# A change to a kernel

A Trainium2 kernel in raw Bass. Each change is traced through the code before it is run; then its result is given, and at the end why.

## The inputs

From the reference program:

~~~python
D_MODEL = 1024
BATCH = 1
SEQ = 512
DEPTH = 2
D_NSA = 512
D_LRU = 512
D_CONV = 512
D_MIX = D_NSA + D_LRU + D_CONV
HEAD_DIM = 64
N_HEADS = D_NSA // HEAD_DIM
N_KV = 2
N_REP = N_HEADS // N_KV
KV_W = N_KV * HEAD_DIM
L_CMP = 32
S_CMP = 16
CMP_HIDDEN = 256
L_SLC = 64
K_SEL = 16
WINDOW = 512
Q_BLOCK = 128
N_BRANCH = 3
ROPE_THETA = 10000.0
LRU_BLOCKS = 8
LRU_BLOCK_W = D_LRU // LRU_BLOCKS
LRU_CONV = 4
LRU_C = 8.0
CONV_K = 31
EPS = 1e-6
NEG = -1e30
FORCE = 1e4
COL_SIZES = (D_NSA, KV_W, KV_W, KV_W, KV_W, KV_W, KV_W, N_HEADS * N_BRANCH,
             D_NSA, D_LRU, D_LRU, D_CONV, D_CONV, D_CONV)
N_IN = D_NSA * 2 + KV_W * 6 + N_HEADS * N_BRANCH + D_LRU * 2 + D_CONV * 3
GRID_W = 64
MEM_LEN = 256
NEG_2 = -1e30
A_HEADS = 8
A_KV_HEADS = 2
B_HEADS = 8
B_KV_HEADS = 2
B_WINDOW = 128
C_HEADS = 8
C_Q_RANK = 256
C_KV_RANK = 128
C_NOPE = 64
C_ROPE = 32
C_V = 64
D_HEADS = 8
D_WIN_R = 8
D_WIN_C = 16
X_HEADS = 4
X_HEAD_DIM = 128
IN_AB = sum(AB_SIZES)
def setup_inputs(seed=0):
    out = dict(first_inputs(seed))
    for name, value in second_inputs(seed + 1).items():
        if name != "x":
            out[name + "_2"] = value
    return out
def setup_inputs(seed=0):
    import zlib
    import numpy as np
    out = dict(_drawn_inputs(seed))
    spreads = {}
    factors = {'norm_g': 3.485,
     'b_gate': 8.0,
     'cmp_pos': 8.0,
     'lru_b_a': 8.0,
     'lru_b_i': 8.0,
     'conv_dw_b': 3.587,
     'conv_ln_g': 6.511,
     'conv_ln_b': 7.163,
     'g_mix_2': 3.475,
     'g_qa_2': 8.0,
     'g_ka_2': 8.0,
     'sink_b_2': 64.0,
     'g_cq_2': 8.0,
     'g_ckv_2': 8.0,
     'rpb_d_2': 6.407,
     'g_xq_2': 7.287,
     'g_mem_2': 4.42}
    for name, (base, spread) in spreads.items():
        noise = np.random.default_rng([zlib.crc32(name.encode()), seed]).standard_normal(out[name].shape)
        drawn = base * np.exp(spread * noise) if base else spread * noise
        out[name] = __import__('jax').numpy.asarray(drawn.astype(out[name].dtype))
    for name, factor in factors.items():
        out[name] = (out[name] * factor).astype(out[name].dtype)
    return out
~~~

## The kernel

This version passes the check below. Parts that the changes do not touch are left out, as marked.

~~~python
from contextlib import ExitStack
import numpy as np
import concourse.bass as bass
from concourse import mybir
F32 = mybir.dt.float32
F32R = mybir.dt.float32r
I32 = mybir.dt.int32
ALU = mybir.AluOpType
ACT = mybir.ActivationFunctionType
AX = mybir.AxisListType
P = 128
T = 512
NT = T // P
D = 1024
DC = D // P
LAYERS = 2
HD = 64
N_CMP = 31
CMP_PAD = 32
L_CMP = 32
S_CMP = 16
CONV_K = 31
LRU_K = 4
FF = 2816
FC = FF // P
FH = FC // 2
MEM = 256
EPS = 1e-6
NEG = -1e30
GRID = 64
CUT = 4
SLOT = CUT * P
RAW_RING = 7
SPLIT_RING = 4
TURN_LAG = 2
VALUE_LAG = 3
OUT_LAG = 7
E_RING = 6
PT_RING = 4
SCORE_BANKS = 3
SUMS = 24
COLS = dict(zip(
    ("q", "k_c", "v_c", "k_s", "v_s", "k_w", "v_w", "g", "z_nsa", "u_lru", "z_lru", "glu_a", "glu_b", "z_conv"),
    np.cumsum([0, 512, 128, 128, 128, 128, 128, 128, 24, 512, 512, 512, 512, 512]).tolist()))
HEAD_KINDS = ("q", "z_nsa", "qn", "qr")
class Strip:
    def __init__(self, part, kind, idx, weight, layer, col, chunks, operand, width=P, cols=T, twice=False, stat=None):
        self.part, self.kind, self.idx, self.weight, self.layer = part, kind, idx, weight, layer
        self.col, self.width, self.chunks, self.operand, self.cols = col, width, chunks, operand, cols
        self.twice, self.stat = twice, stat
        self.whole = kind in ("cmp1", "cmp2")
        self.columns = np.arange(col, col + width)
        if kind in HEAD_KINDS:
            first = col - P * idx + HD * idx
            self.columns = np.concatenate([np.arange(first, first + HD), np.arange(first + 4 * HD, first + 5 * HD)])
class Piece:
    def __init__(self, at, k, m, w, strip):
        self.at, self.k, self.m, self.w, self.strip = at, k, m, w, strip
        self.whole = strip.whole
        self.pool = not self.whole and not (strip.part[0] in ("XK", "XV") and k)
def plan():
    strips = []
    def add(*a, **k):
        strips.append(Strip(*a, **k))
    for l in range(LAYERS):
# ... lines 66 to 71 left out
        for kind, *i in b:
            if kind == "c":
                add(("B", l), "cmp1", tuple(i), "cmp_w1", (l, i[0]), P * i[1], 16, ("cmp", l, i[0]), cols=2 * N_CMP)
            elif kind == "d":
                add(("B", l), "cmp2", i[0], "cmp_w2", (l, i[0]), 0, 2, ("hid", l, i[0]), width=HD, cols=2 * N_CMP, twice=True)
            else:
                add(("B", l), kind, i[0], "w_in", l, COLS[kind] + P * i[0], DC, ("h1", l))
# ... lines 79 to 82 left out
    for l in range(LAYERS):
# ... lines 84 to 92 left out
        else:
            for c in range(2):
                add(("DN", 0), "cq", c, "w_in_cd_2", 0, P * c, DC, ("h2", l))
            add(("DN", 0), "ckv", 0, "w_in_cd_2", 0, 256, DC, ("h2", l))
            add(("DN", 0), "krope", 0, "w_in_cd_2", 0, 320, DC, ("h2", l), width=96)
            for half in range(2):
                for kind, col in (("qd", 416), ("kd", 928), ("vd", 1440)):
                    for c in range(2):
                        add(("DN", half), kind, c, "w_in_cd_2", 0, col + P * (2 * half + c), DC, ("h2", l))
            for half in range(2):
                for i in range(4):
                    add(("C", half), "uq", i, "w_uq_2", 0, 96 * (4 * half + i), 2, ("cq",), width=96)
                    add(("C", half), "ukv", i, "w_ukv_2", 0, P * (4 * half + i), 1, ("ckv",))
            for c in range(DC):
# ... lines 107 to 123 left out
    at, pieces = 0, []
    for n, s in enumerate(strips):
        s.n, s.pieces = n, []
        s.out = 2 * s.width if s.twice else s.width
        for k in range(0, s.chunks, CUT):
            m = min(CUT, s.chunks - k)
            s.pieces.append(len(pieces))
            pieces.append(Piece(at, k, m, s.out, s))
            at += P * m * s.out
    return strips, pieces, at
def part_range(strips, part):
    ns = [s.n for s in strips if s.part == part]
    return range(ns[0], ns[-1] + 1)
PARAMS = []
# ... lines 138 to 144 left out
PARAM_AT = {}
# ... lines 146 to 149 left out
N_PARAM = _at
CONSTS = [("ident", P), ("ones", P), ("halves", P), ("rot", P), ("causal", T), ("cmp_mask", NT * CMP_PAD), ("cmp_any", 1), ("inv_freq", 1)]
EXTRA = [("rotc", P), ("band", 384), ("cos2d", T), ("sin2d", T), ("cos1d", T), ("sin1d", T), ("cosc", T), ("sinc", T),
         ("colmask", GRID)]
CONST_AT, EXTRA_AT = {}, {}
N_CONST = N_EXTRA = 0
# ... lines 156 to 161 left out
def build(nc, stream, x_in, mem_in, pos_in, par_in, const_in, extra_in, lruw_in, bias_in, out, counts):
    STRIPS, PIECES, _ = plan()
    new = {}
    first_pass = counts is None
    with ExitStack() as ctx:
        def sb(name, shape, dt=F32):
            return ctx.enter_context(nc.sbuf_tensor(name, shape, dt))
        sems = {}
        def sem(topic):
            if topic not in sems:
                sems[topic] = ctx.enter_context(nc.semaphore("s_" + topic))
            return sems[topic]
        def mark(topic, key=None, by=1):
            seen = new.setdefault(topic, {})
            seen["#"] = seen.get("#", 0) + by
            assert key is None or key not in seen, (topic, key)
            if key is not None:
                seen[key] = seen["#"]
            return sem(topic), by
        def after(topic, key=None):
            if key is None:
                return sem(topic), new[topic]["#"]
            if first_pass:
                return sem(topic), 1
            return sem(topic), counts[topic][key]
# ... lines 187 to 208 left out
        PAD = CONV_K - 1
        CONV_W = 4 * (PAD + T)
# ... lines 211 to 213 left out
        TEMP = 11 * T
        temp = sb("temp", [P, TEMP])
        def tmp(i, n=T):
            return temp[:, i * T:i * T + n]
        bank = [ctx.enter_context(nc.psum_tensor(f"bank{i}", [P, T], F32)) for i in range(8)]
        def C(name):
            a, w = CONST_AT[name]
            return consts[:, a:a + w]
        def PR(name, l=0, i=0, w=1):
            a, _ = PARAM_AT[(name, l)]
            return par[:, a + i:a + i + w]
# ... lines 225 to 245 left out
        def whole_operand(name, k):
            return cmpf[:, 62 * k:62 * k + 62] if name[0] == "cmp" else hid[:, k, :]
        kc_hi, kc_lo = (t[:, 8, 0:2 * CMP_PAD].rearrange("p (g n) -> p g n", g=2) for t in (side_hi, side_lo))
        def tiles(part):
            kind = part[0]
            out = []
            def qk(hi, lo, chunk, rows, cols):
                return hi[rows, chunk, cols], lo[rows, chunk, cols]
# ... lines 254 to 276 left out
            elif kind in ("A2", "B2", "C2", "D2"):
                half = part[1]
                heads = range(8) if kind in ("A2", "B2") else range(4)
                for j in range(len(heads) // 2):
                    for i in range(NT):
                        for r in range(2):
# ... lines 283 to 307 left out
                            out.append(dict(q=q, k=k, nk=nk, mask=mask, scale=scale, sink=sink, gate=None, pv=pv,
                                            size=2, pos=r, width=HD, y=ybuf[:, yc, qs], chunks=[yc]))
            else:
                for pair in range(2):
                    for i in range(NT):
                        for r in range(2):
# ... lines 314 to 316 left out
                            k = qk(side_hi, side_lo, 4 + pair, slice(0, P), slice(MEM * r, MEM * r + MEM))
                            out.append(dict(q=q, k=k, nk=MEM, mask=None, scale=P ** -0.5, sink=None, gate=None,
                                            pv=[(vx[:, h, b, :], P) for b in range(MEM // P)], size=2, pos=r, width=P,
                                            y=ybuf[:, 2 * pair:2 * pair + 2, qs], chunks=[2 * pair, 2 * pair + 1]))
            return out
# ... lines 322 to 327 left out
        def extra(name):
            a = {"rotc": 0, "band": P, "colmask": P + 384}[name]
            return extra_sb[:, a:a + EXTRA_AT[name][1]]
# ... lines 331 to 345 left out
        E = [tmp(i) for i in range(E_RING)]
        PT = [tmp(E_RING + i) for i in range(PT_RING)]
# ... lines 348 to 350 left out
        def col(i):
            return small[:, i:i + 1]
# ... lines 353 to 366 left out
        UNITS = []
        for s in STRIPS:
            s.units = []
            for u in rope_units(s):
                s.units.append(len(UNITS))
                UNITS.append(u)
        PROGRAM = [("tables",)]
        for l in range(LAYERS):
            PROGRAM += [("norm", ("h1", l), "norm_g", l), ("strips", ("A", l)), ("strips", ("B", l)), ("end",),
                        ("attend", ("NSA", l)), ("split", ("mix", l), (7,)), ("strips", ("PW", l))]
            if l == 1:
                PROGRAM += [("tables2", "2d")]
# ... lines 379 to 401 left out
        FACTOR = {}
        for l in range(LAYERS):
            FACTOR.update({("A", l): ("h1", l), ("AB", 0) if l == 0 else ("DN", 0): ("h2", l), ("XK", l): ("mem", l),
                           ("XQ", l): ("h3", l), ("FF", l, 0): ("h4", l)})
        SOURCE = {}
        for s in STRIPS:
            if s.stat is not None:
                SOURCE.setdefault(s.stat, {})[s.idx] = s.n
        LAST_USE = {("h2", 0): part_range(STRIPS, ("OUT", 1))[-1], ("h1", 1): part_range(STRIPS, ("OUT", 0))[-1],
                    ("h2", 1): part_range(STRIPS, ("FF", 0, 1))[-1]}
        for l in range(LAYERS):
            LAST_USE[("h3", l)] = part_range(STRIPS, ("OUT2", l))[-1]
            LAST_USE[("h4", l)] = part_range(STRIPS, ("XO", l))[-1]
        DEFER = {PROGRAM[i][1] for i in range(len(PROGRAM) - 1) if PROGRAM[i][0] == "strips" and PROGRAM[i + 1][0] == "norm"
                 and PROGRAM[i][1][0] in ("OUT", "XO", "DOWN")}
        BEFORE_ATTENTION = {PROGRAM[i][1] for i in range(len(PROGRAM) - 1) if PROGRAM[i][0] == "strips" and PROGRAM[i + 1][0] == "end"
                            and PROGRAM[i][1][0] != "PW"}
        FOLLOWS = {}
        for i, step in enumerate(PROGRAM):
            if step[0] == "attend":
                FOLLOWS[step[1]] = next(part_range(STRIPS, st[1])[0] for st in PROGRAM[i:] if st[0] == "strips")
        TURNS = [s.n for s in STRIPS if s.kind in ("v_s", "v_w", "v", "vd", "ukv", "xv")]
        for i, n in enumerate(TURNS):
            STRIPS[n].turn = i
        ATT, Y_GROUP, at_tile, at_group = {}, {}, 0, 0
        for step in PROGRAM:
            if step[0] == "attend":
                ts = tiles(step[1])
                family = {"NSA": ("mix", step[1][1]), "X2": ("mix3", step[1][1]), "A2": ("mix2", 0), "B2": ("mix2", 0)}.get(step[1][0], ("mix2", 1))
                for t in ts:
                    t["a"], t["g"] = at_tile, at_group
                    t["first"], t["last"] = t["pos"] == 0, t["pos"] == t["size"] - 1
                    at_tile += 1
                    at_group += t["last"]
                    for c in t["chunks"]:
                        Y_GROUP[family, c] = t["g"]
                ATT[step[1]] = ts
        ENDS = 0
        for i, step in enumerate(PROGRAM):
            if step[0] == "end":
                PROGRAM[i] = ("end", ENDS)
                ENDS += 1
        def split_topic(p):
            return "weights_split_pool" if PIECES[p].pool else "weights_split"
        SLOT_OF, BEFORE_IN_SLOT, used = {}, {}, [None] * SPLIT_RING
        for p, q in enumerate(PIECES):
            if not q.whole:
                SLOT_OF[p] = len(SLOT_OF) % SPLIT_RING
                BEFORE_IN_SLOT[p] = used[SLOT_OF[p]]
                used[SLOT_OF[p]] = p
        def last_of(n):
            return STRIPS[min(n, len(STRIPS) - 1)].pieces[-1]
        def XV(h):
            return temp[:, (6 * T + MEM * h):(6 * T + MEM * h + MEM)]
        def mixed(name, k):
            return ybuf[:, mixed_chunk(name, k), :]
        def mixed_chunk(name, k):
            if name[0] == "mix":
                return (4, 0, 8)[k // 4] + k % 4
            return (k + 4) % 8 if name == ("mix2", 1) else k
        def extras(part):
            ex = {}
            def at(i, *stage):
                ex.setdefault(i, []).append(stage)
            kind = part[0]
            if kind == "NSA":
                l = part[1]
                at(8, "ln_sum", l)
                at(10, "ln_mean", l)
                at(12, "ln_spread", l)
                for c in range(4):
                    at(14 + c, "ln_centre", l, c)
                    at(44 + c, "ln_scale", l, c)
                    at(96 + c // 2, "ln_silu", l, c)
                    at(98 + c // 2, "ln_split", l, c)
                    at(66 + c, "split", ("mix", l), c)
                at(35, "ln_var", l)
                at(37, "ln_factor", l)
                at(41, "ln_spread_factor", l)
                for j in range(3):
                    at(24 * (j + 1) + 10, "split", ("mix", l), 4 + j)
            elif kind == "B2":
                for k in range(4):
                    at(4 + k, "split", ("mix2", 0), k)
                for j in range(3):
                    at(8 * (j + 1) + 8, "split", ("mix2", 0), 4 + j)
            elif part == ("C2", 1):
                for k in range(6):
                    at(2 + k, "split", ("mix2", 1), k)
                at(16, "split", ("mix2", 1), 6)
            elif kind == "X2":
                for k in range(2):
                    at(16 + k, "split", ("mix3", part[1]), k)
            return ex
        LN_MEAN, LN_V, LN_R, LN_T = small[:, 76:80], small[:, 64:68], small[:, 68:72], small[:, 72:76]
        def sums_of(name):
            m, f = name[0] == "mem", name[0] == "first"
            a = 64 + 12 * (m or f)
            n = (MEM if m else T) // P
            if f:
                buf, total = [u_conv[:, 0, PAD:], u_conv[:, 1, PAD:]], u_conv[:, 2, PAD:]
            else:
                buf, total = (mem_sq, mem_sq_sum) if m else (sq, sq_sum)
            return (buf, total, n, 4 * (m or f),
                    small[:, a:a + n], small[:, a + 4:a + 4 + n], small[:, a + 8:a + 8 + n])
        def turn_src(s):
            if s.kind == "v_s" or s.kind == "v":
                return vraw[0], (0, 1)
            if s.kind == "v_w":
                return vraw[1], (2, 3)
            if s.kind == "vd":
                return vraw[s.idx], (2 * s.idx, 2 * s.idx + 1)
            if s.kind == "ukv":
                return vraw4[:, s.idx, :], (None, s.idx)
            return XV(s.idx), None
        def HN(n):
            s = STRIPS[n]
            return raws[n % 4] if s.kind in ("qn", "kn") else LAT(s.kind, s.idx)
        def head_sums(n):
            k = STRIPS[n].kind
            w = 2 if k in ("qn", "kn") else 1
            a = 88 + 24 * (n % 2)
            return (w, {"cq": 256, "ckv": P}.get(k, HD)) + tuple(small[:, a + 8 * i:a + 8 * i + NT * w] for i in range(3))
        def first_strip(name):
            return next(s.n for s in STRIPS if s.operand == name)
        def ends_norm(s):
            return s.kind in ("qn", "kn", "ckv") or s.kind == "cq" and s.idx == 1
        def LAT(kind, c):
            return ybuf[:, c if kind == "cq" else 2, :]
        def NM(a):
            return col(16 + a % E_RING)
        def sums(t):
            at = 136 + t["size"] * (t["g"] % (SUMS // t["size"]))
            return small[:, at:at + t["size"]], small[:, at + SUMS:at + SUMS + t["size"]]
        def MX(a):
            return col(40 + a % E_RING)
        def score_bank(t):
            return bank[1 + t["a"] % SCORE_BANKS][:, 0:t["nk"]]
        def direct(s):
            if s.kind in ("qd", "xq"):
                c = s.idx
                return side_hi[:, c, :], side_lo[:, c, :]
            if s.kind == "kd":
                return side_hi[:, 4 + s.idx, :], side_lo[:, 4 + s.idx, :]
            c, a = 4 + s.idx // 2, MEM * (s.idx % 2)
            return side_hi[:, c, a:a + MEM], side_lo[:, c, a:a + MEM]
        def cmp_strip(l, kv, c):
            return next(s.n for s in STRIPS if s.part == ("B", l) and s.kind == "cmp1" and s.idx == (kv, c))
        sp8n = small[:, 56:64]
        def stages(n, rng, *after_strip):
            for i, stage in enumerate(after_strip):
                if n - 1 - i >= rng[0]:
                    stage(n - 1 - i)
        def flush(rng, *after_strip):
            for n in range(rng[-1] + 1, rng[-1] + 1 + len(after_strip)):
                for i, stage in enumerate(after_strip):
                    if rng[0] <= n - 1 - i <= rng[-1]:
                        stage(n - 1 - i)
        block = ctx.enter_context(nc.Block())
        @block.sync
        def _(sp):
            sp.dma_start(par[:, :], par_in).then_inc(*mark("par_in", 0, 16))
            def load(p):
                q = PIECES[p]
                at, m, w = q.at, q.m, q.w
                if p >= RAW_RING:
                    last = p - RAW_RING
                    sp.wait_ge(*after("weights_used" if PIECES[last].whole else split_topic(last), last))
                sp.dma_start(w_raw[:, p % RAW_RING, 0:m * w], stream[at:at + P * m * w].rearrange("(p f) -> p f", p=P)
                             ).then_inc(*mark(f"weights_in{p % RAW_RING}", p, 16))
# ... lines 572 to 578 left out
            sp.dma_start(ybuf[:, 1, :].bitcast(I32), pos_in.partition_broadcast(P)).then_inc(*mark("pos_in", 0, 16))
            for p in range(STRIPS[2].pieces[0], len(PIECES)):
                load(p)
            for c in range(DC):
# ... lines 583 to 586 left out
        def _(pe):
            def three(dst, w, m, start, stop):
                pe.matmul(dst, w[0], m[0], start=start, stop=False)
                pe.matmul(dst, w[0], m[1], start=False, stop=False)
                return pe.matmul(dst, w[1], m[0], start=False, stop=stop)
            def factor_sum(name):
                _, total, nt, at, _, _, _ = sums_of(name)
                if name == ("h1", 0):
                    pe.wait_ge(*after("const_in", 0))
                pe.wait_ge(*after("squares_added", (name, DC - 1)))
                for i in range(nt):
                    ins = pe.matmul(bank[7][:, at + i:at + i + 1], total[:, P * i:P * i + P], C("ones")[:, 0:1], start=True, stop=True)
                ins.then_inc(*mark("token_sums", name))
                if name == ("h2", 0):
                    factor_sum(("first", 0))
            def factor_spread(name):
                _, _, nt, _, _, r, _ = sums_of(name)
                pe.wait_ge(*after("factor", name))
                for i in range(nt):
                    ins = pe.matmul(bank[7][:, P * i:P * i + P], r[:, i:i + 1].to_broadcast([P, P]), ident, start=True, stop=True)
                ins.then_inc(*mark("factor_spread", name))
                if name == ("h2", 0):
                    r = sums_of(("first", 0))[5]
                    for i in range(nt):
                        ins = pe.matmul(bank[5][:, P * i:P * i + P], r[:, i:i + 1].to_broadcast([P, P]), ident, start=True, stop=True)
                    ins.then_inc(*mark("first_spread", 0))
            def strip(n, fresh, between):
                s = STRIPS[n]
                if n >= 2:
                    pe.wait_ge(*after("strip_taken", n - 2))
                dst = bank[n % 2][0:s.out, 0:s.cols]
                for p in s.pieces:
                    k0, m, w = PIECES[p].k, PIECES[p].m, PIECES[p].w
# ... lines 620 to 623 left out
                    for k in range(k0, k0 + m):
# ... lines 625 to 633 left out
                        if s.whole:
                            ins = pe.matmul(dst, w_raw[:, p % RAW_RING, cols], whole_operand(s.operand, k), start=(k == 0), stop=(k == s.chunks - 1))
                        else:
                            j = SLOT_OF[p]
                            ins = three(dst, (w_hi[:, j, cols], w_lo[:, j, cols]), operand(s.operand, k), k == 0, k == s.chunks - 1)
                    ins.then_inc(*mark("weights_used", p))
            def side(n):
                s = STRIPS[n]
                if ends_norm(s):
                    head_sum(n)
                if s.kind not in ("qn", "kn"):
                    rotate(n)
                if s.n in TURNS:
# ... lines 647 to 673 left out
            def rotate(n):
                s = STRIPS[n]
                for u in s.units:
                    rot, _ = UNITS[u]
                    pe.wait_ge(*after("head_normed" if s.kind in ("qn", "kn") else "strip_taken", n))
                    if u >= 1:
                        pe.wait_ge(*after("rope_taken", u - 1))
                    rows = 96 if s.kind in ("uq", "krope") else P
                    pe.matmul(bank[3][0:rows, :], rot[0:rows, 0:rows], rope_src(s)[0:rows, :], start=True, stop=True
                              ).then_inc(*mark("rotated", u))
# ... lines 684 to 692 left out
                for i in range(NT):
                    for p in parts:
                        ins = pe.matmul(bank[2][:, w * i:w * i + w], hs[p % 2][:, P * i:P * i + P], ones, start=(p == parts[0]), stop=(p == n))
                ins.then_inc(*mark("head_sum", n))
            def late(n):
                s = STRIPS[n]
                if not ends_norm(s):
                    return
                w, _, _, r, _ = head_sums(n)
                pe.wait_ge(*after("head_factor", n))
                if s.kind in ("ckv", "qn"):
                    pe.wait_ge(*after("head_used", n - 1))
                for i in range(NT):
                    for e in range(w):
                        f = r[:, w * i + e:w * i + e + 1].to_broadcast([P, P // w])
                        ins = pe.matmul(bank[6][P // w * e:P // w * e + P // w, P * i:P * i + P], f, ident, start=True, stop=True)
                ins.then_inc(*mark("head_spread", n))
            def later(n):
                if STRIPS[n].kind in ("qn", "kn"):
                    rotate(n)
            def attend(part):
                ts, between = ATT[part], extras(part)
                def scores(pair):
                    for t in pair:
                        a = t["a"]
                        if a >= SCORE_BANKS:
                            pe.wait_ge(*after("maxed", a - SCORE_BANKS))
                    for x, y in ((0, 0), (0, 1), (1, 0)):
                        for t in pair:
                            ins = pe.matmul(score_bank(t), t["q"][x], t["k"][y], start=(x + y == 0), stop=(x == 1))
                            if x == 1:
                                ins.then_inc(*mark("scores", t["a"]))
                def turn(t):
                    a = t["a"]
                    pe.wait_ge(*after("probs", a))
                    if a >= 2:
                        pe.wait_ge(*after("probs_copied", a - 2))
                    for b, (_, rows) in enumerate(t["pv"]):
                        ins = pe.transpose(bank[4 + a % 2][0:rows, P * b:P * b + P], E[a % E_RING][:, P * b:P * b + rows], ident)
                    ins.then_inc(*mark("probs_turned", a))
                def value(t, b):
                    a, g, w, r = t["a"], t["g"], t["width"], t["pos"] % 2
                    v, rows = t["pv"][b]
                    dst = bank[6 + g % 2][HD * r:HD * r + HD, 0:P] if w == HD else bank[6 + g % 2][:, P * r:P * r + P]
                    branches, branch = t["size"] // 2, t["pos"] // 2
                    last = b == len(t["pv"]) - 1
                    ins = pe.matmul(dst, v, PT[a % PT_RING][0:rows, P * b:P * b + P], start=(branch == 0 and b == 0),
                                    stop=(branch == branches - 1 and last))
                    if last:
                        ins.then_inc(*mark("values", a))
                def values(pair):
                    for t in pair:
                        pe.wait_ge(*after("probs_copied", t["a"]))
                        if t["first"] and t["g"] >= 2:
                            pe.wait_ge(*after("outputs_taken", t["g"] - 2))
                    blocks = range(len(pair[0]["pv"]))
                    if pair[0]["width"] == HD:
                        for b in blocks:
                            for t in pair:
                                value(t, b)
                    else:
                        for t in pair:
                            for b in blocks:
                                value(t, b)
                pairs = [ts[i:i + 2] for i in range(0, len(ts), 2)]
                for i in range(len(ts) + OUT_LAG + 1):
                    if i % 2 == 0:
                        s = i // 2
                        if s < len(pairs):
                            scores(pairs[s])
                        if TURN_LAG <= s < len(pairs) + TURN_LAG:
                            for t in pairs[s - TURN_LAG]:
                                turn(t)
                        if VALUE_LAG <= s < len(pairs) + VALUE_LAG:
                            values(pairs[s - VALUE_LAG])
                    for stage in between.get(i, ()):
                        extra_stage(*stage)
            def extra_stage(kind, l, c=None):
                if kind in ("ln_sum", "ln_var"):
                    pe.wait_ge(*after("ln_added" if kind == "ln_sum" else "ln_squares", l))
                    for i in range(NT):
                        ins = pe.matmul(bank[0][:, i:i + 1], u_conv[:, 0, PAD + P * i:PAD + P * i + P], C("ones")[:, 0:1], start=True, stop=True)
                    ins.then_inc(*mark(kind, l))
                elif kind in ("ln_spread", "ln_spread_factor"):
                    pe.wait_ge(*after("ln_mean" if kind == "ln_spread" else "ln_factor", l))
                    f = LN_MEAN if kind == "ln_spread" else LN_R
                    for i in range(NT):
                        ins = pe.matmul(bank[0][:, P * i:P * i + P], f[:, i:i + 1].to_broadcast([P, P]), ident, start=True, stop=True)
                    ins.then_inc(*mark(kind, l))
            def rope_src(s):
                return raws[s.n % 4] if s.kind in ("qn", "kn") else raw[s.n % 2]
            def pe_end(k):
                pe.drain().then_inc(*mark("part_ended_pe", ("P", k)))
                pe.wait_ge(*after("part_ended_act", ("A", k)))
                pe.wait_ge(*after("part_ended", ("D", k)))
            seen = set()
            for step in PROGRAM:
                kind = step[0]
                if kind == "strips":
                    rng = part_range(STRIPS, step[1])
                    name = FACTOR.get(step[1])
                    for n in rng:
                        between = {}
                        if name is not None and n == rng[0] + 1:
                            between = {0: lambda: factor_sum(name), 3 * STRIPS[n].chunks // 4: lambda: factor_spread(name)}
                        strip(n, STRIPS[n].operand not in seen, between)
                        seen.add(STRIPS[n].operand)
                        stages(n, rng, side, late, later)
# ... lines 801 to 809 left out
        def _(act):
            state = {"split": 0}
            def split_to(p_end):
                while state["split"] <= min(p_end, len(PIECES) - 1):
                    p = state["split"]
                    state["split"] += 1
                    if PIECES[p].whole:
                        continue
                    m, w, j = PIECES[p].m, PIECES[p].w, SLOT_OF[p]
                    act.wait_ge(*after(f"weights_in{p % RAW_RING}", p))
                    if BEFORE_IN_SLOT[p] is not None:
                        act.wait_ge(*after("weights_used", BEFORE_IN_SLOT[p]))
                    act.activation(w_hi[:, j, 0:m * w], w_raw[:, p % RAW_RING, 0:m * w], ACT.Copy
                                   ).then_inc(*mark("weights_high", p))
            def high(name, k, src, scale=1.0):
                act.activation(operand(name, k)[0], src, ACT.Copy, scale=scale).then_inc(*mark("operand_high", (name, k)))
            def square(name, c, src):
                buf, total, nt, _, _, _, _ = sums_of(name)
                if c >= 3:
                    act.wait_ge(*after("squares_added", (name, c - 2)))
                act.activation(total if c == 0 else buf[c % 2], src, ACT.Square).then_inc(*mark("squares", (name, c)))
            def norm(name, g, l, last):
                if name in LAST_USE:
                    act.wait_ge(*after("weights_used", last_of(LAST_USE[name])))
                for c in range(DC):
# ... lines 835 to 842 left out
                    high(name, c, x_t[:, c, :], PR(g, l, c))
                if name not in SOURCE:
                    split_to(last_of(first_strip(name) + 1))
                    for c in range(DC):
                        square(name, c, x_t[:, c, :])
            def factor_root(name):
                if name == ("h2", 0):
                    factor_root(("first", 0))
                _, _, _, _, v, r, _ = sums_of(name)
                act.wait_ge(*after("mean_square", name))
                act.activation(r, v, ACT.Sqrt).then_inc(*mark("norm_root", name))
            def factor_copy(name):
                _, _, nt, _, _, _, _ = sums_of(name)
                act.wait_ge(*after("factor_spread", name))
                act.activation(mstd if name[0] == "mem" else rstd[:, :], bank[7][:, 0:P * nt], ACT.Copy).then_inc(*mark("factor_in", name))
# ... lines 858 to 933 left out
            def roped(n):
                s = STRIPS[n]
                for u in s.units:
                    dst = UNITS[u][1]
                    if isinstance(dst, int):
                        rows = 96 if s.kind == "uq" else P
                        act.wait_ge(*after("roped", u))
                        act.activation(side_hi[0:rows, dst, :], rr[0:rows, :], ACT.Copy).then_inc(*mark("roped_high", u))
            def later(n):
                if STRIPS[n].kind in ("qn", "kn"):
                    roped(n)
            def late(n):
                s = STRIPS[n]
                if ends_norm(s) and s.kind in ("cq", "ckv"):
                    for c in range(2 if s.kind == "cq" else 1):
                        act.wait_ge(*after("lat_in", (s.kind, c)))
                        high((s.kind,), c, LAT(s.kind, c))
                if s.kind == "u_lru":
                    l, c = s.layer, s.idx
                    act.wait_ge(*after("lru_b2", (l, c)))
                    act.activation(lr, lr, ACT.Sqrt).then_inc(*mark("lru_root", (l, c)))
            def attend(part):
                ts, between = ATT[part], extras(part)
                def exps(t):
                    a = t["a"]
                    act.wait_ge(*after("maxed", a))
                    e = E[a % E_RING][:, 0:t["nk"]]
                    m = MX(a) if t["sink"] is None else NM(a)
                    total, sinks = sums(t)
                    p = t["pos"]
                    act.activation(e, e, ACT.Exp, bias=m, scale=-1.0, accum_out=total[:, p:p + 1]).then_inc(*mark("exps", a))
                    if t["sink"] is not None:
                        act.activation(sinks[:, p:p + 1], t["sink"], ACT.Exp, bias=m).then_inc(*mark("sinks", a))
                def copy(t):
                    a = t["a"]
                    act.wait_ge(*after("probs_turned", a))
                    if a >= PT_RING:
                        act.wait_ge(*after("values", a - PT_RING))
                    rows, n = t["pv"][0][1], P * len(t["pv"])
                    act.activation(PT[a % PT_RING][0:rows, 0:n], bank[4 + a % 2][0:rows, 0:n], ACT.Copy).then_inc(*mark("probs_copied", a))
# ... lines 974 to 982 left out
            def extra_stage(kind, l, c=None):
# ... lines 984 to 988 left out
                elif kind == "ln_silu":
                    act.wait_ge(*after("ln_scaled", (l, c)))
                    act.activation(acc[:, c, :], acc[:, c, :], ACT.Silu, scale=PR("ln_g", l, c), bias=PR("ln_b", l, c)
                                   ).then_inc(*mark("un_silu", (l, c)))
# ... lines 993 to 995 left out
            def split(name, k):
                g = Y_GROUP.get((name, mixed_chunk(name, k)))
                if g is not None:
                    act.wait_ge(*after("outputs_taken", g))
                high(name, k, mixed(name, k))
            def load_bias(half):
                act.dma_start(bias_t.rearrange("p h a b -> p (h a b)"), bias_in[half]).then_inc(*mark("bias_in", half, 16))
            def sines():
                act.wait_ge(*after("angles", 0))
                act.activation(sin_t[:, :], ybuf[:, 2, :], ACT.Sin).then_inc(*mark("sines", 0))
                act.activation(cos_t[:, :], ybuf[:, 3, :], ACT.Sin).then_inc(*mark("sines", 1))
            def act_end(k):
                act.drain().then_inc(*mark("part_ended_act", ("A", k)))
                act.wait_ge(*after("part_ended_pe", ("P", k)))
                act.wait_ge(*after("part_ended", ("D", k)))
# ... lines 1011 to 1069 left out
        def _(dve):
            state = {"split": 0}
            def settle(ins):
                ins.then_inc(*mark("dve_step"))
                dve.wait_ge(*after("dve_step"))
            def split_to(p_end):
                while state["split"] <= min(p_end, len(PIECES) - 1):
                    p = state["split"]
                    state["split"] += 1
                    if PIECES[p].whole or PIECES[p].pool:
                        continue
                    n, j = PIECES[p].m * PIECES[p].w, SLOT_OF[p]
                    dve.wait_ge(*after("weights_high", p))
                    dve.tensor_tensor(w_lo[:, j, 0:n], w_raw[:, p % RAW_RING, 0:n], w_hi[:, j, 0:n].bitcast(F32), ALU.subtract
                                      ).then_inc(*mark("weights_split", p))
            def low(name, k, src, gain=None):
                hi, lo = operand(name, k)
                dve.wait_ge(*after("operand_high", (name, k)))
                if gain is None:
                    ins = dve.tensor_tensor(lo, src, hi.bitcast(F32), ALU.subtract)
                else:
                    ins = dve.scalar_tensor_tensor(out=lo, in0=src, scalar=gain, in1=hi.bitcast(F32), op0=ALU.mult, op1=ALU.subtract)
                ins.then_inc(*mark("operand", (name, k)))
            def add_squares(name, c):
                buf, total, _, _, _, _, _ = sums_of(name)
                if c:
                    if c == 1:
                        dve.wait_ge(*after("squares", (name, 0)))
                    dve.wait_ge(*after("squares", (name, c)))
                    dve.tensor_tensor(total, total, buf[c % 2], ALU.add).then_inc(*mark("squares_added", (name, c)))
                    dve.wait_ge(*after("squares_added", (name, c)))
            def norm(name, g, l, last):
                for c in range(DC):
                    low(name, c, x_t[:, c, :], PR(g, l, c))
                if name not in SOURCE:
                    split_to(last_of(first_strip(name) + 1))
                    for c in range(DC):
                        add_squares(name, c)
                if last in DEFER:
                    for n in part_range(STRIPS, last)[-2:]:
                        side(n)
            def factor(name):
# ... lines 1112 to 1131 left out
                else:
                    dve.tensor_tensor(r, r, t, ALU.mult).then_inc(*mark("factor", name))
            def scaled(n, dst, rows=P, factor=None):
                s = STRIPS[n]
                f = rstd if factor is None else factor
                return dve.tensor_tensor(dst, bank[n % 2][0:rows, 0:s.cols], f[0:rows, 0:s.cols], ALU.mult)
# ... lines 1138 to 1224 left out
            def head_factor(n):
                w, size, v, r, t = head_sums(n)
                dve.wait_ge(*after("head_sum", n))
                dve.tensor_scalar(v, bank[2][:, 0:NT * w], 1.0 / size, EPS, ALU.mult, ALU.add).then_inc(*mark("head_mean", n))
                dve.wait_ge(*after("head_root", n))
                settle(dve.reciprocal(r, r))
                settle(dve.tensor_tensor(t, r, r, ALU.mult))
                settle(dve.tensor_tensor(t, t, v, ALU.mult))
                settle(dve.tensor_scalar(t, t, -0.5, 1.5, ALU.mult, ALU.add))
                dve.tensor_tensor(r, r, t, ALU.mult).then_inc(*mark("head_factor", n))
# ... lines 1235 to 1250 left out
            def side(n):
# ... lines 1252 to 1268 left out
                if n in TURNS:
                    i, heads = s.turn, turn_src(s)[1]
                    dve.wait_ge(*after("v_turned", i))
                    src = bank[4 + i % 2]
                    if heads is None:
                        ins = dve.tensor_copy(vx[:, s.idx, :, :].rearrange("p a b -> p (a b)"), src[:, 0:MEM])
                    else:
                        src = src[:, :].rearrange("p (b d) -> p b d", b=NT)
                        for r, v in enumerate(heads):
                            if v is not None:
                                ins = dve.tensor_copy(vz[:, v, :, :], src[:, :, HD * r:HD * r + HD])
                    ins.then_inc(*mark("v_stored", i))
# ... lines 1281 to 1294 left out
            def rope(n):
                s = STRIPS[n]
                for u in s.units:
                    dst = UNITS[u][1]
                    rows = 96 if s.kind in ("uq", "krope") else P
                    src = raws[n % 4] if s.kind in ("qn", "kn") else raw[n % 2]
                    dve.wait_ge(*after("rotated", u))
                    table = {("AB", 0): "2d", ("AB", 1): "1d", ("DN", 0): "c"}.get(s.part)
                    if table is not None:
                        dve.wait_ge(*after("tables_in", ("sin", table)))
                        if table == "2d":
                            dve.wait_ge(*after("extra_in", "colmask"))
                    settle(dve.tensor_tensor(rt[0:rows, :], bank[3][0:rows, :], sin_t[0:rows, :], ALU.mult))
                    to = rr if dst != "krope" else krb
                    dve.tensor_tensor(to[0:rows, :], src[0:rows, :], cos_t[0:rows, :], ALU.mult).then_inc(*mark("rope_taken", u))
                    dve.wait_ge(*after("rope_taken", u))
                    dve.tensor_tensor(to[0:rows, :], to[0:rows, :], rt[0:rows, :], ALU.add).then_inc(*mark("roped", u))
                    dve.wait_ge(*after("roped", u))
                    if isinstance(dst, int):
                        dve.wait_ge(*after("roped_high", u))
                        settle(dve.tensor_tensor(side_lo[0:rows, dst, :], rr[0:rows, :], side_hi[0:rows, dst, :].bitcast(F32), ALU.subtract))
                    elif dst == "cmp":
                        cmp_blocks(s.layer, 0)
            def later(n):
                if STRIPS[n].kind in ("qn", "kn"):
                    rope(n)
# ... lines 1321 to 1335 left out
            def cmp_blocks(l, kv):
                if kv == 1:
                    dve.wait_ge(*after("weights_used", last_of(cmp_strip(l, 0, 1))))
                pos = PR("cmp_pos", l, 32 * kv, 32).rearrange("p (a k) -> p a k", a=2)
                dst = cmpf[:, 0:992].rearrange("p (k g n) -> p k g n", k=16, g=2)
                for g in range(2):
                    for odd in range(2):
                        rows = slice(HD * g, HD * g + HD)
                        src = (rr, vcb)[kv][rows, :].rearrange("p (n k a) -> p k a n", k=8, a=2)
                        for part in range(2):
                            ks = slice(8 * part, 8 * part + 8)
                            ins = dve.tensor_tensor(dst[HD * odd:HD * odd + HD, ks, g, :], src[:, :, odd, part:part + N_CMP],
                                                    pos[rows, odd, ks].unsqueeze(2).to_broadcast([HD, 8, N_CMP]), ALU.add)
                ins.then_inc(*mark("cmp_blocks", (l, kv)))
            def attend(part):
                ts, between = ATT[part], extras(part)
                def maxed(t):
                    a, nk = t["a"], t["nk"]
                    dve.wait_ge(*after("scores", a))
                    if a >= E_RING:
                        dve.wait_ge(*after("probs_turned", a - E_RING))
                    x, e = score_bank(t), E[a % E_RING][:, 0:nk]
                    if t["mask"] is not None:
                        ins = dve.tensor_tensor_reduce(e, x, t["mask"], -t["scale"], 3.0e38, ALU.add, ALU.min, MX(a))
                    else:
                        ins = dve.tensor_scalar(e, x, -t["scale"], None, ALU.mult, ALU.min, accum_out=MX(a))
                    if t["sink"] is None:
                        ins.then_inc(*mark("maxed", a))
                    else:
                        settle(ins)
                        dve.tensor_scalar(NM(a), t["sink"], -1.0, MX(a), ALU.mult, ALU.min).then_inc(*mark("maxed", a))
                def normed(t):
                    a = t["a"]
                    total, sinks = (x[:, t["pos"]:t["pos"] + 1] for x in sums(t))
                    if t["sink"] is not None:
                        dve.wait_ge(*after("sinks", a))
                        settle(dve.tensor_tensor(total, total, sinks, ALU.add))
                    else:
                        dve.wait_ge(*after("exps", a))
                    settle(dve.reciprocal(total, total))
                    e = E[a % E_RING][:, 0:t["nk"]]
                    if t["gate"] is not None:
                        ins = dve.tensor_scalar(e, e, total, t["gate"], ALU.mult, ALU.mult)
                    else:
                        ins = dve.tensor_scalar(e, e, total, None, ALU.mult)
                    ins.then_inc(*mark("probs", a))
                def output(t):
                    g, w = t["g"], t["width"]
                    dve.wait_ge(*after("values", t["a"]))
                    o = bank[6 + g % 2][:, 0:P if w == HD else 2 * P]
                    if t["gate"] is not None:
                        ins = dve.tensor_tensor(t["y"], o, t["y"], ALU.mult)
                    else:
                        ins = dve.tensor_copy(t["y"], o if w == HD else o.rearrange("p (r q) -> p r q", r=2))
                    ins.then_inc(*mark("outputs_taken", g))
                for i in range(len(ts) + OUT_LAG + 1):
                    if i == OUT_LAG + 3:
                        split_to(last_of(FOLLOWS[part]))
                    if i < len(ts):
                        maxed(ts[i])
                    if 1 <= i < len(ts) + 1:
                        normed(ts[i - 1])
                    if OUT_LAG <= i < len(ts) + OUT_LAG and ts[i - OUT_LAG]["last"]:
                        output(ts[i - OUT_LAG])
                    for stage in between.get(i, ()):
                        extra_stage(*stage)
            def extra_stage(kind, l, c=None):
                if kind == "split":
                    low(l, c, mixed(l, c))
                elif kind == "ln_mean":
                    dve.wait_ge(*after("ln_sum", l))
                    dve.tensor_scalar(LN_MEAN, bank[0][:, 0:NT], 1.0 / 512, None, ALU.mult).then_inc(*mark("ln_mean", l))
                elif kind == "ln_centre":
                    dve.wait_ge(*after("ln_spread", l))
# ... lines 1410 to 1419 left out
                elif kind == "ln_scale":
                    dve.wait_ge(*after("ln_spread_factor", l))
                    dve.tensor_tensor(acc[:, c, :], acc[:, c, :], bank[0][:, :], ALU.mult).then_inc(*mark("ln_scaled", (l, c)))
                elif kind == "ln_split":
                    low(("un", l), c, acc[:, c, :])
            def dve_end(k):
                dve.drain().then_inc(*mark("part_ended", ("D", k)))
                dve.wait_ge(*after("part_ended_pe", ("P", k)))
                dve.wait_ge(*after("part_ended_act", ("A", k)))
# ... lines 1429 to 1538 left out
            def settle(ins):
                ins.then_inc(*mark("pool_step"))
                pool.wait_ge(*after("pool_step"))
# ... lines 1542 to 1609 left out
def pack_weights(a):
    strips, pieces, size = plan()
    heads = np.concatenate([HD * (j + 4 * r) + np.arange(HD) for j in range(4) for r in range(2)])
    ROWS = {"w_out": np.concatenate([np.arange(4 * P, 8 * P), heads, np.arange(8 * P, 12 * P)]),
# ... lines 1614 to 1632 left out
    def cols(v):
        return v.reshape(-1, P).T
    out = np.zeros((P, N_PARAM), np.float32)
    def put(name, l, v):
        at, w = PARAM_AT[(name, l)]
        out[:v.shape[0], at:at + w] = v
# ... lines 1639 to 1657 left out
def pack_lru(a):
    out = np.zeros((LAYERS, 8, P, P), np.float32)
    for l in range(LAYERS):
        for i, name in enumerate(("lru_w_a", "lru_w_i")):
            for c in range(4):
                for b in range(2):
                    r = slice(HD * b, HD * b + HD)
                    out[l, 4 * i + c, r, r] = a[name][l][2 * c + b]
    return out
def pack_bias(a):
    rpb = a["rpb_d_2"][0]
    wide = np.zeros((8, 16, 31 + 2 * 48), np.float32)
    wide[:, 1:, 48:79] = rpb
    out = np.zeros((P, 8, 15, GRID), np.float32)
    for c in range(GRID):
        out[c] = wide[:, 1:16, 63 - c:127 - c]
        out[GRID + c] = wide[:, 0:15, 63 - c:127 - c]
    return np.ascontiguousarray(out.reshape(P, 2, -1).transpose(1, 0, 2))
def kernel(**inputs):
# ... lines 1677 to 1685 left out
    def program(counts):
        nc = bacc.Bacc("TRN2", target_bir_lowering=False, num_devices=1)
        args = [nc.dram_tensor("in_" + k, v.shape, mybir.dt.from_np(v.dtype), kind="ExternalInput").ap() for k, v in arrays.items()]
        args.append(nc.dram_tensor("out_y", (D, T), F32, kind="ExternalOutput").ap())
        return nc, build(nc, *args, counts)
# ... lines 1691 to 1695 left out
~~~

## The check

Each version is built for the chip and then run in the instruction-level simulator with its race detector on. The run must end, and the outputs must be finite and agree with the reference within bounds. A version can fail by a data race, a semaphore race, a deadlock, NaN or inf, wrong values, a read of memory that it has not written, or a refusal by the build. The simulator fills memory that was never written with NaN and refuses most reads of bytes that still belong to an earlier tile.

## Change 1, to the kernel above

~~~diff
--- before.py
+++ after.py
@@ -37,7 +37,9 @@
 OUT_LAG = 7
 E_RING = 6
 PT_RING = 4
-SCORE_BANKS = 3
+SCORES = (1, 2, 3, 7)
+SCORE_BANKS = len(SCORES)
+OUT_SLOTS = 2
 SUMS = 24
 COLS = dict(zip(
     ("q", "k_c", "v_c", "k_s", "v_s", "k_w", "v_w", "g", "z_nsa", "u_lru", "z_lru", "glu_a", "glu_b", "z_conv"),
@@ -536,7 +538,11 @@
         def MX(a):
             return col(40 + a % E_RING)
         def score_bank(t):
-            return bank[1 + t["a"] % SCORE_BANKS][:, 0:t["nk"]]
+            return bank[SCORES[t["a"] % SCORE_BANKS]][:, 0:t["nk"]]
+        def out_slot(t):
+            w = P if t["width"] == HD else 2 * P
+            at = w * (t["g"] % OUT_SLOTS)
+            return bank[6][:, at:at + w]
         def direct(s):
             if s.kind in ("qd", "xq"):
                 c = s.idx
@@ -733,7 +739,7 @@
                 def value(t, b):
                     a, g, w, r = t["a"], t["g"], t["width"], t["pos"] % 2
                     v, rows = t["pv"][b]
-                    dst = bank[6 + g % 2][HD * r:HD * r + HD, 0:P] if w == HD else bank[6 + g % 2][:, P * r:P * r + P]
+                    dst = out_slot(t)[HD * r:HD * r + HD, :] if w == HD else out_slot(t)[:, P * r:P * r + P]
                     branches, branch = t["size"] // 2, t["pos"] // 2
                     last = b == len(t["pv"]) - 1
                     ins = pe.matmul(dst, v, PT[a % PT_RING][0:rows, P * b:P * b + P], start=(branch == 0 and b == 0),
@@ -1382,7 +1388,7 @@
                 def output(t):
                     g, w = t["g"], t["width"]
                     dve.wait_ge(*after("values", t["a"]))
-                    o = bank[6 + g % 2][:, 0:P if w == HD else 2 * P]
+                    o = out_slot(t)
                     if t["gate"] is not None:
                         ins = dve.tensor_tensor(t["y"], o, t["y"], ALU.mult)
                     else:
~~~

### Trace

1. The diff, in order.
 - Constants: `SCORE_BANKS = 3` becomes `SCORES = (1, 2, 3, 7)` with `SCORE_BANKS = len(SCORES)`, so 4. `OUT_SLOTS = 2` is new.
 - `score_bank`: tile a uses bank 1, 2, 3 or 7 by a % 4, where it was 1 + a % 3.
 - `out_slot`: new; group g uses bank 6 at columns w·(g % 2), with w = 128 for width 64 and 256 for width 128.
 - `value` (PE): its destination moves from `bank[6 + g % 2]` to a slot of bank 6.
 - `output` (DVE): it reads the same slot. No wait or increment is edited, but the key `a - SCORE_BANKS` in `scores` moves from a-3 to a-4.

2. Shapes. For width 64 the slots are columns 0:128 and 128:256. For width 128 they are 0:256 and 256:512. The bank is [128, 512] fp32, 2 KiB per partition, so both forms fit. The output AP for width 64 is [128, 128]; for width 128, `o.rearrange("p (r q) -> p r q", r=2)` takes 256 columns. `value` writes `[HD * r:HD * r + HD, :]`, 64×128, or columns P·r of the slot. PE writing PSUM and DVE reading it are legal, with at most one PSUM input in the `tensor_tensor`. Bounds are sound.

3. Score ring. Do four banks keep the reuse wait right? Tile a=4 returns to bank 1 and waits `after("maxed", 0)`; a=7 returns to bank 7 and waits `maxed` 3. `maxed` is the DVE instruction that reads the scores (in the sink case `settle(ins)` finishes the reading instruction first). The ring and the key share `SCORE_BANKS`, so each reuse follows its reader. The two tiles of a pair are in different banks, for example a=2,3 in banks 3 and 7, so interleaved `start` flags do not meet. The rename closes on that key.

4. Deadlock by the longer ring? Pair s now waits `maxed(2s-4)` and `maxed(2s-3)`, earlier events than the former 2s-3 and 2s-2. `values` still waits `outputs_taken` g-2, with the same two slots. No wait points later in any queue than before, so no cycle is added.

5. Bank 7's other users. `factor_sum` and `factor_spread` write bank 7, and ACT `factor_copy` reads it. Can a score at a % 4 == 3 meet that read? `factor_copy` marks `factor_in` after filling `rstd`, and `scaled` multiplies strip outputs by `rstd`. Where such strips form the q or k operands, that data precedes the scores. Steps named `("end",)` also drain PE, ACT and DVE between norms and attention, at least at `("strips", ("B", l)), ("end",), ("attend", ("NSA", l))`. Parts of `factor`, `side` and the program are left out, so the full list cannot be read. In the other direction, `factor_sum` waits `squares_added`, a DVE event queued after the attention's `maxed` instructions where the norm follows. No failure is shown here.

6. Accumulation flags in bank 6. Does group g+1's `start=True` spoil group g? The Trainium skill's PSUM page says a first matmul clears the has_written bits of the whole bank in the quadrants written, not the data. Groups of size 2 are one pair. Larger groups run their pairs consecutively (`branches = t["size"] // 2`). So g's last accumulating matmul is issued before g+1's first, and PE matmuls complete in program order by the TensorE page. Inside a width-64 pair, r=0 writes partitions 0-63 and r=1 writes 64-127, different quadrants. For width 128 the loop finishes all blocks of one t before the next t. No sum is cut, and bits cleared after g is finished leave its data readable.

7. Bank 6 between engines. Previously g and g+1 were in banks 6 and 7; now both are in bank 6. What orders PE's writes of g+1 against DVE's read of g? PE waits, per tile: `probs_copied` of that tile and, for a first tile, `after("outputs_taken", t["g"] - 2)`. For g+1 that is `outputs_taken` g-1. DVE's read waits `after("values", t["a"])`, the last tile of g. Neither names the other side of the pair (read g, write g+1).

8. Could other waits close it indirectly? Take size-2 groups within one attend part, local group j with tiles 2j and 2j+1.
 - PE issues `values(pair j)` at s=j+3 and `values(pair j+1)` at s=j+4.
 - Before the latter, at s=j+4, PE does `scores(pair j+4)`, needing `maxed` 2j+4 and 2j+5, then `turn(pair j+2)`, needing `probs` 2j+4 and 2j+5. `normed(2j+5)` runs at DVE i=2j+6. `probs_copied` 2j+3 comes from ACT after earlier turns.
 - DVE reads j at `ts[i - OUT_LAG]` with i-7 = 2j+1, so i=2j+8, after `maxed(2j+8)` and `normed(2j+7)`.
 Thus the write of j+1 needs DVE only up to i=2j+6, two trips before the read of j. Nothing forces read before write.

9. Is write before read forced instead? `maxed(2j+8)` waits `scores` 2j+8, issued at s=j+4 before `values(pair j+1)`, and `probs_turned` 2j+2. `normed(2j+7)` waits `exps` 2j+7, or `sinks`, on ACT. ACT's exps depend on `maxed`. Its `copy` waits `values` a-4; part of ACT's loop order is left out, so how far ACT copies precede that exp is not printed. A copy of tile 2j+6 would wait `values` 2j+2, but that needs `probs` 2j+6, and its place before exp 2j+7 is unseen.

10. Test that gap with numbers, j=0. DVE output of g=0 is at i=8; PE `values` of tiles 2,3 is at s=4. For write-before-read to hold throughout, an event at or before DVE i=8 must wait `values` 3 or a later PE increment. `copy(7)` is the ACT instruction waiting `values` 3, and it needs `probs_turned` 7. That is `turn(pair 3)` at PE s=5, which also issues `scores` of tiles 10 and 11 first, waiting `maxed` 6 and 7, and needs `probs` 7 from `normed(7)` at i=8. In i=8, `normed(7)` is issued just before `output(1)`, and `output` does not wait for `probs_turned` 7. Through `copy(7)`, `values` 3 is therefore not known complete at the read. The hidden ACT lines cannot supply it through `copy(7)` without an event later than `normed(7)`.

11. Does disjointness save it? Slot 0 is columns 0:128 and slot 1 is 128:256, so no byte overlaps. But the PSUM page states that a TensorE write and a VectorE read of one bank × quadrant at once raise a collision even at disjoint columns, with no hardware arbitration. Both sides here span all four quadrants of bank 6: the DVE read covers 128 partitions, and the pair writes 0-63 and 64-127. PE becomes free for g+1 two DVE trips before the read of g, so overlap is reachable on every group boundary of this shape.

12. In the attention loops the remaining stages use other banks: transposes stay in 4 and 5, LN statistics in 0; `head_spread` is in 6 outside the attention loops. Nothing else was moved.

13. Weighing. The score ring, flags and shapes hold. The one printed fault is that bank 6 holds both output slots, with PE's writes of g+1 unordered against DVE's read of g. The finished values would otherwise be right, so the failure forecast is a PSUM bank conflict between PE and DVE in an attention part. The remaining doubt is whether the check sees it with disjoint columns.

Verdict before the run: it fails with a data race (chance of passing: 17 in 100).

### Result

The version failed with a data race.

~~~text
PsumBankConflict: PSUM bank conflict (core 0): DVE READ(bank6) and the earlier PE WRITE(bank6) both use PSUM bank 6, partitions 0-31, and nothing orders them: the earlier instruction is PE instruction #1010 and engine DVE is only synchronized with PE instructions through #1004.
Prior Instruction I-2667 :  PE Matmult wait:S[s_probs_copied]>=8 out=[dt.float32@bank6_set+128:[[512, 64], [1, 128]]] in=[dt.float32@temp_set+4096:[[5632, 32], [1, 128]], dt.float32@vcz_set:[[128, 32], [1, 64]]] start_tensor_calc=True stop_tensor_calc=False tile_size=(32, 64) tile_position=(0, 0)  update:S[s_values]++1
Current Instruction I-20730 : DVE TensorTensor wait:S[s_values]>=6 out=[dt.float32@ybuf_set:[[6144, 128], [1, 128]]] in=[dt.float32@bank6_set:[[512, 128], [1, 128]], dt.float32@ybuf_set:[[6144, 128], [1, 128]]] op=AluOpType.mult  update:S[s_outputs_taken]++1
~~~

## Trying a fix

Step 7 found it. PE #1010 writes group 1 at `bank6_set+128`, after `s_probs_copied` 8; DVE's `TensorTensor` reads group 0 in bank 6 after `s_values` 6, synchronized only through #1004. Before writing g+1, PE must wait for g's read; `out_slot` removed the bank separation.

~~~diff
--- before.py
+++ after.py
@@ -750,6 +750,6 @@
                     for t in pair:
                         pe.wait_ge(*after("probs_copied", t["a"]))
-                        if t["first"] and t["g"] >= 2:
-                            pe.wait_ge(*after("outputs_taken", t["g"] - 2))
+                        if t["first"] and t["g"] >= 1:
+                            pe.wait_ge(*after("outputs_taken", t["g"] - 1))
                     blocks = range(len(pair[0]["pv"]))
                     if pair[0]["width"] == HD:
~~~

Every first write of a group now follows the preceding group's read, across parts too. The awaited output needs only scores, turns and values that PE queued earlier, so the printed order has no cycle. Four score banks and both slots stay. The remaining risks are left-out ACT copies or weight splits placed so that the later wait deadlocks, and a hidden conflict over bank 7; both seem likely to be absent. Chance of passing: 85 in 100.

The patched version passed the check.

The run confirms the repair under this check: with scores still in bank 7, the guess that left-out ACT lines cause no deadlock held. It is not proof for a chip, where the patched version was not run. The patch cures the fault but gives up overlapping a group's read with the next group's values, so the second output slot buys none. The forecast's "needs only scores, turns and values" is false: `normed` also waits `exps` or `sinks` from ACT. ACT's loop order is left out, so the absence of a cycle rests on the run and not on the printed lines.

## Why change 1 failed

The rule, from the Trainium skill's PSUM page, is that two engines may not use one PSUM bank and quadrant at once, whatever the columns. Before the change, `bank[6 + g % 2]` put neighbouring groups in different banks, and the g-2 wait ordered the groups that shared one. A chip would be harmed where the two accesses overlap: the page reports `PSUM_COLLISION` for a TensorE write with a VectorE read even at disjoint columns, with corrupted reads.

The trace in hindsight. Steps 7, 8 and 11 decided it, and they hold. Steps 8 to 10 worked with groups of two tiles; the reported pair begins with group 0 of six tiles (read at i = 12, next group's write at pair step 6), with the same two-trip gap. Steps 5 and 9 leaned on left-out lines (`factor`, the program, ACT's loop). The first result settles step 13's doubt whether disjoint columns are flagged. The patched version keeps bank 7 in `SCORES` and passed, so the check found no conflict at the place that step 5 left open.

To carry over. When a change packs two buffers of a PSUM ring into one bank at different columns, check that every access of one engine to one slot is ordered with every access of another engine to the neighbouring slot, reads and writes alike, wherever the two share a 32-partition quadrant. In a ring of two slots, a reuse wait keyed two back does not order the use just before it, in the other slot, which is enough while the slots share no bank and quadrant; where they do and two engines use them, that neighbouring use must be ordered too, by this wait or by another.
